# A change to a kernel

A Trainium2 kernel in raw Bass. Each change is traced through the code before it is run; then its result is given, and at the end why.

## The inputs

From the reference program:

~~~python
D_MODEL = 1024
BATCH = 1
SEQ = 256
DEPTH = 1
POOL_WIDTH = D_MODEL // 2
POOL_WINDOWS = (2, 4, 8, 16)
POOL_GROUPS = len(POOL_WINDOWS)
POOL_GC = POOL_WIDTH // POOL_GROUPS
HEAD_DIM = 64
ATTN_HEADS = (D_MODEL // 2) // HEAD_DIM
ATTN_WIDTH = ATTN_HEADS * HEAD_DIM
MOBA_BLOCK = 256
MOBA_TOPK = 3
QUERY_CHUNK = 64
ROPE_THETA = 500000.0
ROT_DIM = HEAD_DIM // 4
N_BRANCH = 2
IN_WIDTH = 2 * POOL_WIDTH + 4 * ATTN_WIDTH + N_BRANCH * D_MODEL
EPS = 1e-6
D_MIX = D_MODEL
RET_HEADS = 4
RET_DK = 128
RET_DV = 128
RET_CHUNK = 128
NSA_HEADS = 8
NSA_KV_GROUPS = 2
NSA_HPG = NSA_HEADS // NSA_KV_GROUPS
NSA_DH = 64
CMP_LEN = 32
CMP_STRIDE = 16
CMP_HID = 256
SEL_BLOCK = 64
SEL_TOPN = 16
WINDOW = 512
Q_BLOCK = 128
FORCED_SCORE = 1e9
ROPE_THETA_2 = 10000.0
PEER_HEADS = 8
PEER_NKEYS = 128
PEER_EXPERTS = PEER_NKEYS * PEER_NKEYS
PEER_TOPK = 16
PEER_DQ = 256
PEER_DHALF = PEER_DQ // 2
PEER_TOK_BLOCK = 128
NORM_EPS = 1e-6
KV_COLS = NSA_KV_GROUPS * NSA_DH
def setup_inputs(seed=0):
    out = dict(first_inputs(seed))
    for name, value in second_inputs(seed + 1).items():
        if name != "x":
            out[name + "_2"] = value
    return out
def setup_inputs(seed=0):
    import zlib
    import numpy as np
    out = dict(_drawn_inputs(seed))
    spreads = {}
    factors = {'b_ada': 8.0,
     'g_norm': 5.375,
     'pool_scale': 4.367,
     'b_ada_2': 3.038,
     'g_norm_mix_2': 7.641,
     'pe_cmp_k_2': 8.0,
     'pe_cmp_v_2': 7.079,
     'w_cmp_k1_2': 3.254,
     'b_cmp_k1_2': 8.0,
     'w_cmp_k2_2': 3.15,
     'b_cmp_v1_2': 40.959,
     'g_norm_ffn_2': 6.717,
     'g_norm_final_2': 7.839}
    for name, (base, spread) in spreads.items():
        noise = np.random.default_rng([zlib.crc32(name.encode()), seed]).standard_normal(out[name].shape)
        drawn = base * np.exp(spread * noise) if base else spread * noise
        out[name] = __import__('jax').numpy.asarray(drawn.astype(out[name].dtype))
    for name, factor in factors.items():
        out[name] = (out[name] * factor).astype(out[name].dtype)
    return out
~~~

## The kernel

This version passes the check below. Parts that the changes do not touch are left out, as marked.

~~~python
from contextlib import ExitStack
import numpy as np
import concourse.bass as bass
from concourse import mybir
F32 = mybir.dt.float32
F32R = mybir.dt.float32r
U32 = mybir.dt.uint32
ALU = mybir.AluOpType
ACT = mybir.ActivationFunctionType
AX = mybir.AxisListType.X
P = 128
T = 256
NT = T // P
D = 1024
C = D // P
EPS = 1e-6
ROOT_D = 32.0
PANEL = C * 512
SLOTS = 4
H = 8
NEG = -1e30
LOWEST = -3e38
NCMP = 15
# ... lines 24 to 29 stand in the diff
REP = P // FEW
NB = TD // BATCH
J0 = 44
STAGE = 8
ROW_BUFFERS = 6
TAKE = 8
SUM_COLUMN = [8 + 7 * k // 4 for k in range(FEW)]
EARLY_ROW = [100 + 2 * k for k in range(ROW_BUFFERS)]
ROW_COLUMN = [SUM_COLUMN[k] + 1 for k in range(FEW - ROW_BUFFERS)]
TAKE_COLUMN = [1 + k // 2 for k in range(TAKE)]
TAKE_COLUMN += [SUM_COLUMN[TAKE * (k // TAKE - 1)] + 1 + k % TAKE for k in range(TAKE, FEW)]
FOLD_COLUMN = 122
LATE_ORDER = [(1, 0), (1, 1), (0, 0), (0, 1)]
TAIL_ROWS = [(0, 0, FEW, 0), (0, FEW, 0, 1), (1, 0, 0, 0), (1, FEW, FEW, 1)]
LAST_BATCH = P - 4
GATE_LOAD = [10 + 16 * k for k in range(4)]
GATE_SUM = [20 + 16 * k for k in range(4)]
GATE_ROW = [48, 80]
GATE_ADD = [54, 86]
UP_SPLIT = 4
GS_GROUP = 2
POOL_UP = []
DVE_UP = list(range(P))
# ... lines 53 to 62 left out
STREAM += [("in2", 5, PANEL, "pe"), ("in2b", None, C * 280, "pe"), ("in2", 4, PANEL, "pe"),
# ... lines 64 to 80 left out
def ada_after(order, done):
    out = []
    while done[0] < len(ADA) and ADA[done[0]] < order:
        out.append(ADA[done[0]])
        done[0] += 1
    return out
def steps():
# ... lines 88 to 147 left out
    out.extend(("sum", last, c) for c in range(4, C))
# ... lines 149 to 237 left out
HIGH_AT = [("hT3", 0), ("G", 14336), ("G", 7168), ("hT3", 0), ("G", 14336), ("G", 7168), ("G", 12288)]
HIGH_AT += [(("hT3", 0), ("G", 14336), ("G", 2048))[k % 3] for k in range(13)]
HIGH_AT += [("ring", 1536), ("hT3", 0), ("G", 9216), ("ring", 1536)]
HIGH_AT += [("hT3", 0), ("G", 7168), ("ring", 1536), ("G", 12288)]
HIGH_AT += [("G", 2048), ("G", 7168), ("G", 12800), ("ring", 1536), ("G", 5120), ("ring", 5632)]
HIGH_AT += [("G", 2048), ("G", 7168), ("ring", 1536), ("hT3", 0), ("G", 7168), ("ring", 1536), ("hT3", 0), ("G", 7168)]
HIGH_AT += [("G", 2048), ("G", 5120), ("hT3", 0), ("ring", 5632)]
# ... lines 245 to 292 left out
    pack = lambda xs: np.ascontiguousarray(np.concatenate([np.asarray(x, f) for _, x in xs], 1))
    offsets = {}
    for xs in (parts, keep):
        at = 0
        for name, x in xs:
            offsets[name] = (at, x.shape[1])
            at += x.shape[1]
    return pack(parts), pack(keep), np.ascontiguousarray(band.reshape(P, -1), dtype=f), offsets
def program(nc, d, out):
    offsets = d["offsets"]
    with ExitStack() as ctx:
        address = {}
        def sb(name, cols):
            address[name] = (nc.sbuf_base + 31) // 32 * 32
            return ctx.enter_context(nc.sbuf_tensor(name, [P, cols], F32))
        sem = lambda name: ctx.enter_context(nc.semaphore(name))
        G = sb("G", P * T)
        ring = sb("ring", (RAW + 2 * SPLIT) * D)
        x = sb("x", NT * D)
        hT3 = sb("hT3", C * T)
        rows = sb("rows", 3 * D)
        gateA, gfin, gateB = (rows[:, k * D:(k + 1) * D] for k in range(3))
        n_tab, n_keep = d["tab"].shape[1], d["keep"].shape[1]
# ... lines 316 to 321 stand in the diff
        gs_r = over("gs_r", "x", 0, 2 * GS_GROUP * (2 * TD + FEW))
        wq_high_r = over("wq_high_r", "G", TMP + 9216, 3 * HALF)
        wq_low_r = over("wq_low_r", "G", 0, TMP)
        places = {place: over(f"{place[0]}_{place[1]}_r", place[0], place[1] + (TMP if place[0] == "G" else 0), HALF)
                  for place in dict.fromkeys(HIGH_AT + SPLIT_ROWS)}
        w_both_r = over("w_both_r", "x", D + 2 * T, 2 * T)
        hot_r = over("hot_r", "tab", 0, 6 * BATCH * P)
        split_r = over("split_r", "ring", RAW * D, 2 * SPLIT * D)
        h_high_r, h_low_r = over("h_high_r", "rows", 0, C * T), over("h_low_r", "hT3", 0, C * T)
        def view(tensor, off, *dims):
            n = int(np.prod(dims))
            v = tensor[:, off:off + n]
            if len(dims) == 1:
                return v
            names = "abcd"[:len(dims)]
            sizes = {names[k]: dims[k] for k in range(1, len(dims))}
            return v.rearrange(f"p ({' '.join(names)}) -> p {' '.join(names)}", **sizes)
        def table(name, *dims):
            at, n = offsets[name]
            return view(keep if name in ("ident", "iota", "ones", "lane") else tab, at, *(dims or (n,)))
        slot = [view(G, k * PANEL, PANEL) for k in range(SLOTS)]
        tmp = lambda off, *dims: view(G, TMP + off, *dims)
        rtm = lambda off, *dims: view(ring, off, *dims)
        ident, ones = table("ident"), table("ones")
        rope1 = table("rope1", 2, NT, 8)
        ropeR = table("ropeR", 2, NT, 64)
        ropeN = table("ropeN", 2, NT, 32)
        decay = table("decay", 4, 3 * P)
        mask = table("mask")
        cmpadd, cmpok = table("cmpadd", NT, NCMP), table("cmpok", NT, NCMP)
        acc = [view(tab, n_tab + 512 * k, 512) for k in range(2)]
        gate2 = view(tab, offsets["decay"][0], D)
        xv = view(x, 0, NT, D)
        hT = [tmp(0, C, T), tmp(0, C, T), tmp(5120, C, T)]
        x0_high, x0_low = (view(places[p], 0, C, T) for p in SPLIT_ROWS[:2])
        x1_high, x1_low = (view(places[p], 0, C, T) for p in (("ring", 3584), ("G", 0)))
        up_high = [view(places["ring", 5632], 1024 * k, 4, T) for k in range(2)]
        up_rows_low = [view(places["G", 0], 1024 * k, 4, T) for k in range(2)]
        mT_high = [view(places[p], 0, C, T) for p in (("G", 5120), ("ring", 3584))]
        mT_low = [view(places[p], 0, C, T) for p in (("ring", 5632), ("G", 0))]
        xn = [tmp(12288, NT, D), tmp(9216, NT, D), tmp(9216, NT, D)]
        row = view(G, TMP + 2048, 512)[0:1, :]
# ... lines 364 to 371 left out
        pbuf = [rtm(384 * k, 384) for k in range(2)] + [rows[:, 0:384]]
# ... lines 373 to 380 left out
        kv_twice = view(hT3, 0, 4, NT, 2 * P)
# ... lines 382 to 394 left out
        def col(*dims):
            n = int(np.prod(dims))
            v = view(small, s_at[0], *dims)
# ... lines 398 to 417 left out
        v16, i16u = tmp(8192, NT, 16, K16), tmp(8704, NT, 16, K16)
        cand = tmp(9728, H, K16, K16)
        eq = tmp(11776, H, K16, K16)
        tv = tmp(13824, H, K16)
        tju = tmp(13952, H, K16)
        taf = tmp(14208, 2, H, K16)
        sel3 = tmp(14464, 3, NT, P)
        sm8 = tmp(15232, H)
        stage = tmp(15360, 2, STAGE, FEW)
        row_buffer = [tmp(8192 + k * D, D) for k in range(ROW_BUFFERS)]
        few = tmp(14336, D)
        flat = view(tab, 6 * BATCH * P, P)
        row_id, z_id, row_w, row_z = (view(tab, 6 * BATCH * P + P + FEW * k, FEW) for k in range(4))
        O1 = [view(hot_r, 512 * k, BATCH, P) for k in range(2)]
        O2 = [view(hot_r, 1024 + 1024 * k, BATCH, 2, P) for k in range(2)]
        picks = view(x, D, 2, T)
        w_low = [view(x, 512 * k, BATCH, P) for k in range(2)]
        w_both = view(w_both_r, 0, 2, T)
        gate_half = view(tab, 0, 4, 512)
        gate_acc = [view(tab, 2048 + 512 * k, 512) for k in range(2)]
        gs = [view(gs_r, GS_GROUP * (2 * TD + FEW) * k, GS_GROUP, 2 * TD + FEW) for k in range(2)]
        raw = view(ring, 0, RAW, D)
# ... lines 440 to 445 stand in the diff
        z_few = nc.dram_tensor("z_few", (P, P, FEW), F32, kind="Internal").ap()
        z_cells = z_few.rearrange("i j (f o) -> (i j f) o", o=1)
        up_rows = d["up"].rearrange("j i d -> (j i) d")
        iota = table("iota")
        pair = [None] + [ctx.enter_context(nc.psum_tensor(f"banks{2 * b}", [P, 1024], F32)) for b in (1, 2)]
        ps = [ctx.enter_context(nc.psum_tensor(f"bank{b}", [P, 512], F32)) for b in (0, 1, 6, 7)]
        ps = ps[0:2] + [pair[1 + b // 2][:, (b % 2) * 512:(b % 2) * 512 + 512] for b in range(4)] + ps[2:4]
        wpair = [view(pair[1 + b], 0, BATCH, 2, P) for b in range(2)]
        row_sum = pair[1][:, :]
        full = [sem(f"bank{b}_full") for b in range(6)]
        freed = [sem(f"bank{b}_freed") for b in range(6)]
        panel_in = [[sem(f"panel_in{k}_{half}") for half in range(2)] for k in range(SLOTS)]
        first_in = sem("first_in")
        row_full, row_copied, row_cols, start_cols = sem("row_full"), sem("row_copied"), sem("row_cols"), sem("start_cols")
        squares = sem("squares")
        x_turned = sem("x_turned")
        x_added, xg_ready, squares_b = sem("x_added"), sem("xg_ready"), sem("squares_b")
        consts_in, tables_in, band_in = sem("consts_in"), sem("tables_in"), sem("band_in")
        gateA_in, w2_in = sem("gateA_in"), sem("w2_in")
        x_in, twice_ready = sem("x_in"), sem("twice_ready")
        acc_ready = sem("acc_ready")
        dve_chain = sem("dve_chain")
        var_ready, rstd_ready, xn_ready = sem("var_ready"), sem("rstd_ready"), sem("xn_ready")
        c2_exp, half_set = sem("c2_exp"), sem("half_set")
        mod_ready = sem("mod_ready")
        smax, sexp, snorm = sem("smax"), sem("sexp"), sem("snorm")
        pv_done = sem("pv_done")
        o_freed, ret_merged, stats_done = sem("o_freed"), sem("ret_merged"), sem("stats_done")
        y_ready, y_pool_ready = sem("y_ready"), sem("y_pool_ready")
        merged_ready = sem("merged_ready")
        x_ready, kc_cleared, ret_normed = sem("x_ready"), sem("kc_cleared"), sem("ret_normed")
        blk_ready, cmp_ready, cmpe, cmpp = sem("blk_ready"), sem("cmp_ready"), sem("cmpe"), sem("cmpp")
        ret_copied = sem("ret_copied")
        ret_p, ret_done, gn_var, gn_rstd = sem("ret_p"), sem("ret_done"), sem("gn_var"), sem("gn_rstd")
        sel_ready = sem("sel_ready")
        wexp, wexp_in = sem("wexp"), sem("wexp_in")
        selT_full = sem("selT_full")
        raw_in = [sem(f"raw_in{k}") for k in range(RAW)]
        high_ready, low_ready = sem("high_ready"), sem("low_ready")
        up_low_dve, up_low_pool = sem("up_low_dve"), sem("up_low_pool")
# ... lines 486 to 491 stand in the diff
        split_high, split_low, split_low_dve, split_part = (sem(f"split_{k}") for k in ("high", "low", "low_dve", "part"))
        up_high_ready, m_high_ready = sem("up_high_ready"), sem("m_high_ready")
        x1_high_ready, x1_low_ready = sem("x1_high_ready"), sem("x1_low_ready")
        h_high_ready, h_low_ready = sem("h_high_ready"), sem("h_low_ready")
        col_done, gelu_done = sem("col_done"), sem("gelu_done")
        picks_copied, w_added, w_low_copied = sem("picks_copied"), sem("w_added"), sem("w_low_copied")
        x_saved, x_reloaded = sem("x_saved"), sem("x_reloaded")
        hot_ready, w_full = sem("hot_ready"), sem("w_full")
        w_done, w_copied, z_done = sem("w_done"), sem("w_copied"), sem("z_done")
        gs_high, gs_low = sem("gs_high"), sem("gs_low")
        gate_in, gate_step, gate_full = sem("gate_in"), sem("gate_step"), sem("gate_full")
        sum_done, gated, y2_ready, squares2 = sem("sum_done"), sem("gated"), sem("y2_ready"), sem("squares2")
        out_ready, stored = sem("out_ready"), sem("stored")
        ring_free = sem("ring_free")
        def head_buffer(hh):
            return hh % 2 if hh < H else hh % 3
        def bank_to_fill(eng, s):
            b, _, before, _ = USE[s]
            if before:
                eng.wait_ge(freed[b], before)
            return ps[b]
        def bank_full(ins, s):
# ... lines 514 to 550 left out
        def unit_views(k):
            n, half = UNITS[k]
            at = (n % SLOTS) * PANEL
            if STREAM[n][0] in ("poolup", "attnup"):
                cols = slice(half * 512, (half + 1) * 512)
                raw_half, low = (view(v, at, 4, D)[:, :, cols] for v in (G, wq_low_r))
                words = HALF
            else:
                words = STREAM[n][2] // 2
                raw_half, low = (view(v, at + half * words, 4, words // 4) for v in (G, wq_low_r))
            high = view(places[HIGH_AT[k]], 0, 4, words // 4)
# ... lines 562 to 576 left out
        def wq_half(h):
# ... lines 578 to 580 left out
            high = view(wq_high_r, ((h + 1) % 3) * HALF, HALF)
            return n, slot[n % SLOTS][:, part], high, view(wq_low_r, at, HALF)
        def with_weights(j):
            return BATCH * sum(column < j for column in KEEP_COLUMN)
        def late_columns(j):
            return sum(with_weights(k) > 0 for k in range(j + 1))
# ... lines 587 to 597 left out
        def _(sp):
# ... lines 599 to 625 left out
            for n in range(RAW, 2 * P):
# ... lines 627 to 632 left out
                if RAW + STAGE - 1 <= n < P + RAW and (n - RAW + 1) % STAGE == 0:
                    m = (n - RAW + 1) // STAGE - 1
                    sp.wait_ge(gelu_done, STAGE * (m + 1))
                    sp.dma_start(z_few[:, m * STAGE:(m + 1) * STAGE, :], stage[:, m % 2]).then_inc(z_stored[m % 2], 16)
# ... lines 637 to 644 left out
            sp.wait_ge(col_done, P + 64)
# ... lines 646 to 657 left out
        def _(pool):
# ... lines 659 to 699 left out
            def take(k):
                m = k // TAKE
                if k == 0:
                    for half in range(2):
                        pool.wait_ge(z_stored[half], 16 * (P // STAGE // 2))
# ... lines 705 to 728 left out
        def _(act):
# ... lines 730 to 734 left out
            for t in range(NT):
                nc.scalar.activation(xn[0][:, t, :], xv[:, t, :], ACT.Copy, scale=rstd[:, t:t + 1]).then_inc(xn_ready, 1)
            act.wait_ge(row_full, 1)
            nc.scalar.activation(row, ps[6][0:1, :], ACT.Copy).then_inc(row_copied, 1)
# ... lines 739 to 747 left out
            def x0_high_part(t, half):
                evacuated(act, ("xT", 0, t, half))
                c, tok = slice(4 * half, 4 * half + 4), slice(t * P, (t + 1) * P)
                nc.scalar.activation(x0_high[:, c, tok], hT[0][:, c, tok], ACT.Copy).then_inc(x0_high_ready, 1)
            def unit_high(k):
# ... lines 753 to 763 left out
                nc.scalar.activation(high, raw_half, ACT.Copy).then_inc(split_high, 1)
            def expert_high(n):
                act.wait_ge(raw_in[n % RAW], 16 * (n // RAW + 1))
                nc.scalar.activation(split_parts(n)[:, 0, :], raw[:, n % RAW, :], ACT.Copy).then_inc(high_ready, 1)
            def query_high(h):
# ... lines 769 to 775 left out
                nc.scalar.activation(high, raw_half, ACT.Copy).then_inc(wq_high, 1)
            for s in STEPS:
# ... lines 778 to 781 left out
                elif kind == "xT" and s[1] > 0:
# ... lines 783 to 786 left out
                    dst, ready = (x1_high, x1_high_ready) if b == 1 else (h_high, h_high_ready)
# ... lines 788 to 809 left out
                elif kind == "xout":
                    act.wait_ge(rstd_ready, 3)
                    for t in range(NT):
                        nc.scalar.activation(xv[:, t, :], xg[:, t, :], ACT.Copy, scale=r_pair[:, t, 0:1]).then_inc(x_ready, 1)
                elif kind == "twice":
                    k, which = s[1], (0, 1, 2, 4)[(2, 0, 1, 3)[s[1]]]
                    for t in range(NT):
# ... lines 817 to 819 left out
                        nc.scalar.activation(dst, src.unsqueeze(2).to_broadcast([P, 2, 2, 64]), ACT.Copy).then_inc(twice_ready, 1)
                elif kind == "proj":
# ... lines 822 to 824 left out
                    elif name == "in1" and i in (4, 0):
                        src = bank_read(act, s)
                        dst = v_nat if i == 4 else u_nat
                        bank_free(nc.scalar.activation(dst[:, t, :], src[:, :], ACT.Copy), s)
                    elif name == "in1" and i in (5, 1):
# ... lines 830 to 832 left out
                        bank_free(nc.scalar.activation(z[:, t, :], src[:, :], ACT.Copy, scale=0.5), s)
# ... lines 834 to 840 left out
                    elif name == "in2" and i == 2:
                        src = bank_read(act, s)
                        bank_free(nc.scalar.activation(v_nat[:, t, :], src[:, :], ACT.Copy), s)
                    elif name == "in2" and i == 3:
                        src = bank_read(act, s)
                        nc.scalar.activation(eza[:, t, :], src[:, :], ACT.Tanh, scale=0.5)
                        bank_free(nc.scalar.activation(za[:, t, :], src[:, :], ACT.Copy, scale=0.5), s)
                elif kind == "qkT" or kind == "rT":
                    src = bank_read(act, s)
                    dst = qkT[:, s[1], :, s[2] * P:(s[2] + 1) * P]
                    bank_free(nc.scalar.activation(dst, src[:, :].rearrange("p (c n) -> p c n", c=4), ACT.Copy), s)
                elif kind == "nqT":
                    src = bank_read(act, s)
                    dst = nqT[:, :, s[1] * P:(s[1] + 1) * P]
                    bank_free(nc.scalar.activation(dst, src[:, :].rearrange("p (c n) -> p c n", c=4), ACT.Copy), s)
                elif kind == "kvT":
                    src = bank_read(act, s)[:, :].rearrange("p (g n) -> p g n", g=2)
                    dst = kvT[:, s[1], :, :]
                    if s[1] < 2:
                        nc.scalar.activation(dst[0:64, :, :], src[0:64, :, :], ACT.Copy)
                        ins = nc.scalar.activation(dst[64:P, :, 0:T - 1], src[64:P, :, 1:T], ACT.Copy)
                    else:
                        ins = nc.scalar.activation(dst, src, ACT.Copy)
# ... lines 864 to 866 left out
                elif kind == "pT":
# ... lines 868 to 871 left out
                    bank_free(nc.scalar.activation(ptbuf[hh % 2], src[:, 0:384], ACT.Copy), s)
                elif kind == "poolT":
                    src = bank_read(act, s)
                    bank_free(nc.scalar.activation(dT[:, 2 * s[1]:2 * s[1] + 2, :],
                                                   src[:, :].rearrange("p (g n) -> p g n", g=2), ACT.Copy), s)
                elif kind in ("oT", "upT"):
                    src = bank_read(act, s)
                    dst = up_high[1 if kind == "oT" else 0][:, :, s[1] * P:(s[1] + 1) * P]
                    nc.scalar.activation(dst, src[:, :].rearrange("p (c n) -> p c n", c=4), ACT.Copy).then_inc(up_high_ready, 1)
                elif kind == "mT":
# ... lines 882 to 884 left out
                    nc.scalar.activation(dst, src[:, :].rearrange("p (c n) -> p c n", c=4), ACT.Copy).then_inc(m_high_ready, 1)
# ... lines 886 to 888 left out
                elif kind == "retC":
                    act.wait_ge(ret_done, 4)
                    for t in range(NT):
                        nc.scalar.activation(merged[1][:, t, 0:512], ps[4 + t][:, :], ACT.Copy).then_inc(ret_copied, 1)
                elif kind == "hid":
                    src = bank_read(act, s)[0:2 * NCMP, 0:2 * P].rearrange("p (c n) -> p c n", c=2)
                    bank_free(nc.scalar.activation(hid_nat[0:2 * NCMP, s[1]], src, ACT.Copy), s)
# ... lines 896 to 901 left out
                elif kind == "cmpK":
                    src = bank_read(act, s)
                    act.wait_ge(kc_cleared, 1)
                    for odd in range(2):
                        rows = slice(64 * odd, 64 * odd + 64)
                        ins = nc.scalar.activation(kcT[rows, :, odd, :],
                                                   src[rows, 0:30].rearrange("p (g n) -> p g n", g=2), ACT.Copy)
                    bank_free(ins, s)
                elif kind == "cmpV":
                    src = bank_read(act, s)
                    bank_free(nc.scalar.activation(vcomp[0:NCMP, :, :], src[0:NCMP, 0:128]
                                                   .rearrange("p (g e) -> p g e", g=2), ACT.Copy), s)
# ... lines 914 to 916 left out
                elif kind == "cmpT":
                    src = bank_read(act, s)
                    bank_free(nc.scalar.activation(pcT[:, s[1], :], src[:, 0:P], ACT.Copy), s)
                elif kind == "peerq":
                    if s[1] % 2 == 0 and s[1] < 6:
                        for h in (s[1] + 2, s[1] + 3):
                            query_high(h)
                    elif s[1] == 6:
                        for n in range(SPLIT):
                            expert_high(n)
                    src = bank_read(act, s)
                    bank_free(nc.scalar.activation(qpT[:, 2 * s[1]:2 * s[1] + 2, :],
                                                   src[:, :].rearrange("p (g n) -> p g n", g=2), ACT.Copy), s)
                elif kind == "peers":
                    src = bank_read(act, s)
                    t, part = divmod(s[1], 4)
                    bank_free(nc.scalar.activation(s_all[:, t, 4 * part:4 * part + 4, :],
                                                   src[:, :].rearrange("p (g n) -> p g n", g=4), ACT.Copy), s)
                if kind == "wout":
                    _, b, half, t = s
                    k, c = 4 * b + 2 * t + half, slice(half * 512, (half + 1) * 512)
                    act.wait_ge(x_added, k + 1)
                    ins = nc.scalar.activation(xn[1][:, t, c], xv[:, t, c], ACT.Square, accum_out=sqx[:, t, half:half + 1])
                    if b == 0:
                        act.wait_ge(xg_ready, k + 1)
                        ins = nc.scalar.activation(ps[4 + 2 * half + t][:, :], xg[:, t, c], ACT.Square, accum_out=sqg[:, t, half:half + 1])
                    ins.then_inc(squares_b, 1)
                if s == ("proj", "in2", 4, 1):
# ... lines 945 to 951 stand in the diff
                    nc.scalar.activation(zbuf[:, 0:done], src[:, 0:done], ACT.Gelu_apprx_tanh)
                if done < TD:
                    nc.scalar.activation(Gv[:, j, done:TD], src[:, done:TD], ACT.Gelu_apprx_tanh)
                if j % STAGE == 0 and m >= 2:
                    act.wait_ge(z_stored[m % 2], 16 * (m // 2))
                ins = nc.scalar.activation(stage[:, m % 2, j % STAGE, :], src[:, TD:T], ACT.Gelu_apprx_tanh)
                ins.then_inc(gelu_done, 1)
            def copy_low(m):
                act.wait_ge(w_full, m + 1)
                if m >= 2:
                    act.wait_ge(w_added, m - 1)
                nc.scalar.activation(w_low[m % 2], wpair[m % 2][:, :, 1, :], ACT.Copy).then_inc(w_low_copied, 1)
            def keep_weights(m):
                act.wait_ge(w_added, m + 1)
                lo = before_weights(m)
                src = wpair[m % 2][:, :, 0, :].rearrange("p t j -> p j t")
# ... lines 968 to 973 stand in the diff
                if j == J0 - 2:
                    act.wait_ge(x_saved, 16)
                    act.wait_ge(selT_full, 1)
                    nc.scalar.activation(w_both[:, 0, :], pick[2], ACT.Copy).then_inc(picks_copied, 1)
                    nc.scalar.activation(picks, ps[4][:, :].rearrange("p (r t) -> p r t", r=2), ACT.Copy).then_inc(picks_copied, 1)
                if j == J0 - 4:
                    act.wait_ge(wexp_in, 1)
                    nc.scalar.activation(sel3[:, 2], sel3[:, 2], ACT.Exp).then_inc(wexp, 1)
                    nc.scalar.activation(dummy[:, 2:3], ones[:, 0:1], ACT.Gelu_apprx_tanh)
                if j in BATCH_COLUMN:
                    copy_low(BATCH_COLUMN.index(j))
                if j in KEEP_COLUMN:
                    keep_weights(KEEP_COLUMN.index(j))
            act.wait_ge(w_done, NB)
            for n in range(P):
                if n < SPLIT:
                    act.wait_ge(col_done, P - SPLIT + n + 1)
                else:
                    act.wait_ge(col_done, P + max(n - UP_SPLIT + 1, 0))
                expert_high(P + n)
                if n % GS_GROUP == 0:
                    k, part = n // GS_GROUP, slice(n, n + GS_GROUP)
                    if k >= 2:
                        act.wait_ge(col_done, P + GS_GROUP * (k - 1))
                    if late_columns(n + GS_GROUP - 1):
                        act.wait_ge(z_done, late_columns(n + GS_GROUP - 1))
                    nc.scalar.activation(gs[k % 2][:, :, 0:TD], Gv[:, part, :], ACT.Copy)
                    nc.scalar.activation(gs[k % 2][:, :, TD:TD + FEW], Gv[:, part, 0:FEW], ACT.Copy).then_inc(gs_high, 1)
            act.wait_ge(few_added, 2)
            for half in range(2):
                c = slice(half * 512, (half + 1) * 512)
                act.wait_ge(sum_done, half + 1)
                nc.scalar.activation(few[0:FEW, c], ps[6 + half][FEW:P, :], ACT.Copy).then_inc(few_moved, 1)
# ... lines 1007 to 1012 left out
        def _(pe_):
# ... lines 1014 to 1029 left out
            def make_row():
                w = slot[ROWS[0] % SLOTS].rearrange("p (c n) -> p c n", c=C)
                for half in range(2):
                    wait_panel(pe_, ROWS[0], (half,))
                    for c in range(4 * half, 4 * half + 4):
                        ins = mm(ps[6][0:1, :], c1[:, c:c + 1], w[:, c, :], start=(c == 0), stop=(c == C - 1))
# ... lines 1036 to 1060 left out
            def products(k, outs, x_high, x_low, chunk, x_ready, thirds=(0, 1, 2)):
                _, w_high, w_low = unit_views(k)
                begins, ends = chunk == 0, UNIT_END[k] in STEPS
                if 0 in thirds:
                    pe_.wait_ge(split_high, k + 1)
                    x_ready(0)
                    for o, tok, _ in outs:
                        for c in range(4):
                            mm(o, x_high[:, chunk + c, tok], w_high[:, c, :], start=(begins and c == 0), stop=False,
                               skip_group_check=True)
                if 1 in thirds:
                    x_ready(1)
                    for o, tok, _ in outs:
                        for c in range(4):
                            mm(o, x_low[:, chunk + c, tok], w_high[:, c, :], start=False, stop=False, skip_group_check=True)
# ... lines 1076 to 1078 left out
                for o, tok, step in outs:
                    for c in range(4):
                        ins = mm(o, x_high[:, chunk + c, tok], w_low[:, c, :], start=False, stop=(ends and c == 3),
                                 skip_group_check=True)
# ... lines 1083 to 1086 left out
            def row_high(units, o, tok, x_high, x_ready):
                for k in units:
# ... lines 1089 to 1092 left out
                    for c in range(4):
                        mm(o, x_high[:, 4 * half + c, tok], w_high[:, c, :], start=(half == 0 and c == 0), stop=False,
                           skip_group_check=True)
                    wait_low(pe_, k)
                    for c in range(4):
                        mm(o, x_high[:, 4 * half + c, tok], w_low[:, c, :], start=False, stop=False, skip_group_check=True)
            def row_low(units, o, tok, x_low, x_ready):
                for k in units:
# ... lines 1101 to 1103 left out
                    for c in range(4):
                        ins = mm(o, x_low[:, 4 * half + c, tok], w_high[:, c, :], start=False, stop=(half == 1 and c == 3),
                                 skip_group_check=True)
# ... lines 1107 to 1118 left out
            for s in STEPS:
# ... lines 1120 to 1230 left out
                elif kind == "pv":
# ... lines 1232 to 1247 left out
                    mm(ps[6][:, cols], pt[:, 0:P], v[0], start=first, stop=last, skip_group_check=True)
                    mm(ps[7][:, cols], pt[:, P:2 * P], v[0], start=first, stop=False, skip_group_check=True)
                    mm(ps[7][:, cols], pt[:, 2 * P:3 * P], v[1], start=False, stop=last, skip_group_check=True)\
                        .then_inc(pv_done, 1)
                elif kind == "poolT":
# ... lines 1253 to 1258 left out
                    for k in range(2):
                        g = 2 * half + k
                        mm(bank[:, k * T:(k + 1) * T], u_nat[:, 0, g * P:(g + 1) * P], band[:, 0, g, :],
                           start=True, stop=False, skip_group_check=True)
                        ins = mm(bank[:, k * T + P:(k + 1) * T], u_nat[:, 1, g * P:(g + 1) * P], band[:, 1, g, P:T],
                                 start=False, stop=True, skip_group_check=True)
# ... lines 1265 to 1381 left out
                elif kind == "retO":
# ... lines 1383 to 1389 left out
                    mm(ps[4][:, c], r[:, 0:P], v_nat[:, 0, c], start=True, stop=True, skip_group_check=True)
                    mm(ps[5][:, c], r[:, P:T], v_nat[:, 0, c], start=True, stop=False, skip_group_check=True)
                    mm(ps[5][:, c], r[:, T:3 * P], v_nat[:, 1, c], start=False, stop=True, skip_group_check=True)\
# ... lines 1393 to 1398 left out
                elif kind == "cmpO":
# ... lines 1400 to 1402 left out
                    mm(ps[6 + t][:, :], pcT[:, t, :], vbd.rearrange("p h e -> p (h e)"), start=False, stop=False,
                       skip_group_check=True)
                elif kind == "peerq":
# ... lines 1406 to 1410 left out
                    for half in range(2):
# ... lines 1412 to 1416 left out
                        for g, (o, q) in enumerate(outs):
                            for c in range(4):
                                mm(o, high[:, c, q], h_high[:, 4 * half + c, :], start=(half == 0 and c == 0 and g % 2 == 0),
                                   stop=False, skip_group_check=True)
                        pe_.wait_ge(wq_low, h + 1)
                        for o, q in outs:
                            for c in range(4):
                                mm(o, low[:, c, q], h_high[:, 4 * half + c, :], start=False, stop=False, skip_group_check=True)
                        pe_.wait_ge(h_low_ready, 1 + half)
                        for g, (o, q) in enumerate(outs):
                            for c in range(4):
                                ins = mm(o, high[:, c, q], h_low[:, 4 * half + c, :], start=False, stop=(half == 1 and c == 3),
                                         skip_group_check=True)
                            if half == 1 and g % 2 == 1:
                                bank_full(ins, ("peerq", k + g // 2))
                            elif g == 3:
                                ins.then_inc(wq_done, 1)
                elif kind == "peers":
                    t, part = divmod(s[1], 4)
                    w = wait_panel(pe_, AT[("subkeys", None)])[:, 0:2048].rearrange("p (g n) -> p g n", g=16)
                    bank = bank_to_fill(pe_, s)
                    for g in range(4):
                        if t == 0 and g % 2 == 0:
                            evacuated(pe_, ("peerq", 2 * part + g // 2))
                        ins = mm(bank[:, g * P:(g + 1) * P], qpT[:, 4 * part + g, t * P:(t + 1) * P], w[:, 4 * part + g, :],
                                 start=True, stop=True)
                    bank_full(ins, s)
            for b in range(6):
                pe_.wait_ge(freed[b], freed_count[b])
            pe_.wait_ge(o_freed, 4)
            def down(j):
                w = [wsplit[:, j % SPLIT, part, :].rearrange("p (c i) -> p c i", c=C) for part in range(2)]
# ... lines 1449 to 1461 stand in the diff
                if m >= 2:
                    pe_.wait_ge(w_done, m - 1)
                    pe_.wait_ge(w_copied, m - 1)
                for t in range(BATCH):
                    ins = mm(wpair[m % 2][:, t, :, :], O1[m % 2][:, t, :], O2[m % 2][:, t, :, :], start=True, stop=True)
                ins.then_inc(w_full, 1)
            pe_.wait_ge(h_high_ready, 1)
            pe_.wait_ge(h_low_ready, 1)
            for j in range(P):
                if j == J0 - 2:
                    pe_.wait_ge(sel_ready, 1)
                    for k in range(3):
                        for t in range(NT):
                            ins = nc.tensor.transpose(pick[k][:, t * P:(t + 1) * P], sel3[:, k, t, :], ident)
                    ins.then_inc(selT_full, 1)
                down(j)
                if j in BATCH_COLUMN:
                    weights(BATCH_COLUMN.index(j))
            def up_parts(n):
                g, w = gs[n // GS_GROUP % 2][:, n % GS_GROUP, :], split_parts(P + n)
                first, both, first_low = g[:, FEW:TD], g[:, TD:TD + 2 * FEW], g[:, TD + 2 * FEW:2 * TD + FEW]
                halves = [(half, slice(half * 512, (half + 1) * 512)) for half in range(2)]
                return first, both, first_low, w, halves
            def up(n):
# ... lines 1486 to 1488 left out
                for half, cols in halves:
                    mm(ps[4 + half][:, :], first, w[:, 0, cols], start=(n == 0), stop=False, skip_group_check=True)
# ... lines 1491 to 1493 left out
                for half, cols in halves:
                    mm(ps[6 + half][:, :], both, w[:, 0, cols], start=(n == 0), stop=False, skip_group_check=True)
                for half, cols in halves:
                    mm(ps[4 + half][:, :], first_low, w[:, 0, cols], start=False, stop=False, skip_group_check=True)
                wait_up_low(pe_, n)
                for half, cols in halves:
                    mm(ps[4 + half][:, :], first, w[:, 1, cols], start=False, stop=False, skip_group_check=True)
                for half, cols in halves:
                    ins = mm(ps[6 + half][:, :], both, w[:, 1, cols], start=False, stop=False, skip_group_check=True)
                ins.then_inc(col_done, 1)
# ... lines 1504 to 1507 left out
            def last_up(n):
# ... lines 1509 to 1513 left out
                for half, cols in halves:
                    mm(ps[6 + half][:, :], both, w[:, 0, cols], start=False, stop=False, skip_group_check=True)
                    mm(ps[6 + half][:, :], both, w[:, 1, cols], start=False, stop=True, skip_group_check=True).then_inc(sum_done, 1)
                for half, cols in halves:
                    mm(ps[4 + half][:, :], first, w[:, 0, cols], start=False, stop=False, skip_group_check=True)
                    mm(ps[4 + half][:, :], first_low, w[:, 0, cols], start=False, stop=False, skip_group_check=True)
                    mm(ps[4 + half][:, :], first, w[:, 1, cols], start=False, stop=True, skip_group_check=True).then_inc(sum_done, 1)
# ... lines 1521 to 1524 left out
        def _(dve):
# ... lines 1526 to 1563 left out
            def ada(s):
# ... lines 1565 to 1572 left out
                for c in range(C):
                    sum_step(n, k, c, part, a)
            def sum_step(n, k, c, part, a):
                w = wait_panel(dve, n, (2 * c // C,)).rearrange("p (c n) -> p c n", c=C)
# ... lines 1577 to 1579 left out
                else:
                    ins = stt(out=a if c == C - 1 else part, in0=w[:, c, :], scalar=cc[:, c:c + 1], in1=part,
                              op0=ALU.mult, op1=ALU.add)
                if c < C - 1:
# ... lines 1584 to 1678 left out
            for s in STEPS:
# ... lines 1680 to 1745 left out
                elif kind == "sum":
# ... lines 1747 to 1751 left out
                    if c == C - 1:
# ... lines 1753 to 1918 left out
            for half in range(2):
# ... lines 1920 to 1923 left out
                tt(h_low[:, c, :], hT[2][:, c, :], h_high[:, c, :].bitcast(F32), ALU.subtract).then_inc(h_low_ready, 1)
# ... lines 1925 to 1928 left out
            def top16(*several):
                done = [0] * len(several)
                for step in range(5):
                    lo = slice(0, 8) if step < 3 else slice(8, 16)
                    for k, (values, best, where) in enumerate(several):
                        if step:
                            dve.wait_ge(dve_chain, done[k])
# ... lines 1936 to 1941 left out
                        done[k] = mark(ins)
                dve.wait_ge(dve_chain, done[-1])
# ... lines 1944 to 2002 left out
                              in1=w_both[:, :, tok:tok + 1].bitcast(F32).to_broadcast([P, 2, P]), op0=ALU.is_equal, op1=ALU.mult)
                ins.then_inc(hot_ready, 1)
            def add_low(m):
                dve.wait_ge(w_low_copied, m + 1)
                high = wpair[m % 2][:, :, 0, :]
                tt(high, high, w_low[m % 2], ALU.add).then_inc(w_added, 1)
            def weigh(m):
                dve.wait_ge(w_copied, m + 1)
                hi = before_weights(m)
                g = Gv[:, 0:hi, m * BATCH:(m + 1) * BATCH]
                tt(g, wpair[m % 2][:, :, 0, :].rearrange("p t j -> p j t")[:, 0:hi, :], g, ALU.mult).then_inc(w_done, 1)
            def gate_sum(step):
                c, k = step % C, step // C
                w, scale = gate_half[:, c % 4, :], sc2[:, c:c + 1]
                if step % 4 == 0:
                    dve.wait_ge(gate_in, 16 * (step // 4 + 1))
                if c == 0:
                    ts(gate_acc[k], w, scale, None, ALU.mult).then_inc(gate_step, 1)
                else:
                    dve.wait_ge(gate_step, step)
                    stt(out=gate_acc[k], in0=w, scalar=scale, in1=gate_acc[k], op0=ALU.mult, op1=ALU.add).then_inc(gate_step, 1)
            def weigh_late(j):
# ... lines 2025 to 2033 stand in the diff
                    add_low(BATCH_COLUMN.index(j))
                if j in KEEP_COLUMN:
                    weigh(KEEP_COLUMN.index(j))
                if j in BATCH_COLUMN and BATCH_COLUMN.index(j) + 2 < NB:
                    build(BATCH_COLUMN.index(j) + 2)
            def add_row(k):
                b, m = k % ROW_BUFFERS, k // TAKE
                if k % TAKE == 0:
                    part = slice(k, k + TAKE)
                    dve.wait_ge(z_taken[m % 2], 16 * TAKE * (m // 2 + 1))
                    dve.wait_ge(few_named, 3 * REP)
                    tt(row_w[:, part], row_w[:, part], row_z[:, part], ALU.mult).then_inc(few_weighed, 1)
                    dve.wait_ge(few_weighed, m + 1)
                dve.wait_ge(row_fetched[b], 16 * (k // ROW_BUFFERS + 1))
                if k == 0:
                    ins = ts(row_sum, row_buffer[b], row_w[:, 0:1], None, ALU.mult)
                else:
                    dve.wait_ge(row_used, k)
                    ins = stt(out=row_sum, in0=row_buffer[b], scalar=row_w[:, k:k + 1], in1=row_sum, op0=ALU.mult, op1=ALU.add)
                ins.then_inc(row_used, 1)
            for n in range(P):
                if n % GS_GROUP == 0:
                    k = n // GS_GROUP
                    g = gs[k % 2]
                    dve.wait_ge(gs_high, k + 1)
                    tt(g[:, :, TD + FEW:2 * TD + FEW], Gv[:, n:n + GS_GROUP, :], g[:, :, 0:TD].bitcast(F32), ALU.subtract)\
                        .then_inc(gs_low, 1)
                if n in DVE_UP:
                    w = split_parts(P + n)
                    dve.wait_ge(high_ready, P + n + 1)
                    tt(w[:, 1, :], raw[:, n % RAW, :], w[:, 0, :].bitcast(F32), ALU.subtract).then_inc(up_low_dve, 1)
# ... lines 2065 to 2115 left out
def kernel(**inputs):
# ... lines 2117 to 2126 left out
    arrays = {
# ... lines 2128 to 2149 left out
        "down": a["peer_down_2"][0].reshape(P, P, C, P).transpose(1, 3, 2, 0).reshape(P, P, -1),
# ... lines 2151 to 2162 left out
~~~

## The check

Each version is built for the chip and then run in the instruction-level simulator with its race detector on. The run must end, and the outputs must be finite and agree with the reference within bounds. A version can fail by a data race, a semaphore race, a deadlock, NaN or inf, wrong values, a read of memory that it has not written, or a refusal by the build. The simulator fills memory that was never written with NaN and refuses most reads of bytes that still belong to an earlier tile.

## Change 1, to the kernel above

~~~diff
--- before.py
+++ after.py
@@ -24,6 +24,7 @@
 K16 = 16
 RAW = 4
 SPLIT = 2
+JOINED = 46
 BATCH = 4
 FEW = 64
 TD = T - FEW
@@ -316,6 +317,7 @@
         tab = sb("tab", n_tab + 1024)
         keep = sb("keep", n_keep)
         small = sb("small", 744)
+        z_low = sb("z_low", T)[:, :]
         TMP = SLOTS * PANEL
         HALF = PANEL // 2
         over = lambda name, first, off, cols: nc.alloc_sbuf_tensor_at(name, [P, cols], F32R, offset=address[first] + 4 * off)
@@ -440,6 +442,7 @@
         wsplit = view(split_r, 0, SPLIT, 2, D)
         h_high = view(h_high_r, 0, C, T)
         h_low = view(h_low_r, 0, C, T)
+        h_both = view(over("h_both_r", "hT3", 0, 2 * C * T), 0, 2, C, T)
         up_split = [wsplit[:, 0], wsplit[:, 1], view(h_high_r, 0, 2, D), view(h_low_r, 0, 2, D)]
         x_back, gfin2, fin = view(G, 0, NT, D), view(G, 2 * D, D), view(G, 4 * D, NT, D)
         Gv = view(G, 0, P, TD)
@@ -486,6 +489,7 @@
         few_named, few_weighed, row_used = sem("few_named"), sem("few_weighed"), sem("row_used")
         row_fetched = [sem(f"row_fetched{k}") for k in range(ROW_BUFFERS)]
         z_stored, z_taken = ([sem(f"{name}{k}") for k in range(2)] for name in ("z_stored", "z_taken"))
+        low_summed, z_low_moved, z_joined = sem("low_summed"), sem("z_low_moved"), sem("z_joined")
         few_moved, few_added, gate_added = sem("few_moved"), sem("few_added"), sem("gate_added")
         wq_high, wq_low, wq_done = sem("wq_high"), sem("wq_low"), sem("wq_done")
         x0_high_ready, x0_low_ready = sem("x0_high_ready"), sem("x0_low_ready")
@@ -945,7 +949,9 @@
                     act.dma_start(w2k, d["w2k"]).then_inc(w2_in, 16)
                     act.dma_start(w2v, d["w2v"]).then_inc(w2_in, 16)
             def gelu(j):
-                src, done, m = ps[j % 2][:, 0:T], with_weights(j), j // STAGE
+                src, done, m = ps[j % 2][:, 0:T] if j < JOINED else ps[j % 2][:, T:2 * T], with_weights(j), j // STAGE
+                if j >= JOINED:
+                    act.wait_ge(z_joined, j - JOINED + 1)
                 if done:
                     if with_weights(j - 1):
                         act.wait_ge(z_done, late_columns(j - 1))
@@ -968,6 +974,11 @@
                 nc.scalar.activation(Gv[:, lo:P, m * BATCH:(m + 1) * BATCH], src[:, lo:P, :], ACT.Copy).then_inc(w_copied, 1)
             nc.scalar.activation(dummy[:, 3:4], ones[:, 0:1], ACT.Gelu_apprx_tanh)
             for j in range(P):
+                if j >= JOINED:
+                    act.wait_ge(low_summed, j - JOINED + 1)
+                    if j > JOINED:
+                        act.wait_ge(z_joined, j - JOINED)
+                    nc.scalar.activation(z_low, ps[j % 2][:, 0:T], ACT.Copy).then_inc(z_low_moved, 1)
                 act.wait_ge(col_done, j + 1)
                 expert_high(j + SPLIT) if j + SPLIT < P else None
                 gelu(j)
@@ -1449,13 +1460,18 @@
                 if j >= 2:
                     pe_.wait_ge(gelu_done, j - 1)
                 pe_.wait_ge(high_ready, j + 1)
-                o = ps[j % 2][:, 0:T]
+                o = ps[j % 2][:, 0:T] if j < JOINED else ps[j % 2][:, T:2 * T]
                 for c in range(C):
-                    mm(o, w[0][:, c, :], h_high[:, c, :], start=(c == 0), stop=False)
-                    mm(o, w[0][:, c, :], h_low[:, c, :], start=False, stop=False)
+                    if j < JOINED:
+                        mm(o, w[0][:, c, :], h_high[:, c, :], start=(c == 0), stop=False)
+                        mm(o, w[0][:, c, :], h_low[:, c, :], start=False, stop=False)
+                    else:
+                        ins = mm(ps[j % 2][:, :], w[0][:, c, :], h_both[:, :, c, :], start=(c == 0), stop=False, skip_group_check=True)
+                if j >= JOINED:
+                    ins.then_inc(low_summed, 1)
                 pe_.wait_ge(low_ready, j + 1)
                 for c in range(C):
-                    ins = mm(o, w[1][:, c, :], h_high[:, c, :], start=False, stop=(c == C - 1))
+                    ins = mm(o, w[1][:, c, :], h_high[:, c, :], start=False, stop=(c == C - 1), skip_group_check=(j >= JOINED))
                 ins.then_inc(col_done, 1)
             def weights(m):
                 pe_.wait_ge(hot_ready, m + 1)
@@ -2025,9 +2041,16 @@
                 dve.wait_ge(gelu_done, j + 1)
                 g = Gv[:, j, 0:with_weights(j)]
                 tt(g, zbuf[:, 0:with_weights(j)], g, ALU.mult).then_inc(z_done, 1)
+            def join(j):
+                dve.wait_ge(col_done, j + 1)
+                dve.wait_ge(z_low_moved, j - JOINED + 1)
+                z = ps[j % 2][:, T:2 * T]
+                tt(z, z, z_low, ALU.add).then_inc(z_joined, 1)
             for m in range(2):
                 build(m)
             for j in range(J0, P):
+                if j >= JOINED:
+                    join(j)
                 if with_weights(j):
                     weigh_late(j)
                 if j in BATCH_COLUMN:
~~~

### Trace

1. The diff, hunk by hunk.
- Constant `JOINED = 46`.
- New SBUF tensor `z_low`, [128, 256] fp32, 1 KiB per partition.
- `h_both`: an F32R view at the address of `hT3`, `2 * C * T` = 4096 words, shaped (2, C, T).
- Semaphores `low_summed`, `z_low_moved`, `z_joined`.
- `gelu(j)` reads `ps[j % 2][:, T:2 * T]` for j ≥ 46, after `z_joined`.
- ACT loop: for j ≥ 46, waits on `low_summed` and `z_joined`, then copies `ps[j % 2][:, 0:T]` to `z_low`.
- `down(j)`: for j ≥ 46, eight 512-column matmuls on `h_both`, an increment of `low_summed`, then the `w[1]` matmuls into columns 256:512.
- DVE `join(j)`: adds `z_low` into `ps[j % 2][:, T:2 * T]`.

2. Layout of `h_both`. `hT3 = sb("hT3", C * T)` is 2048 words, 8192 bytes, a multiple of 32, and `rows = sb("rows", 3 * D)` follows at once. Does index 0 give the low part and index 1 the high part? `h_low_r` lies over `"hT3", 0` and `h_high_r` over `"rows", 0`, each 2048 words. So `h_both[:, 0]` covers the bytes of `h_low` and `h_both[:, 1]` those of `h_high`. The view ends 2048 words into the 3072 of `rows`, inside allocated memory. The writers use the names `h_low_r` and `h_high_r`; no line writes under `h_both_r`. The bytes themselves are written before `down(46)`: earlier columns wait on `h_high_ready` and `h_low_ready`. How the simulator treats a read under a second name is not printed, and the Trainium skill does not say. This stays an open possibility.

3. Operand legality. `h_both[:, :, c, :]` is [128, 2, 256], step 2048 words between the halves, within the partition and far below the 16-bit step limit. 512 moving columns give 512 fp32 outputs, exactly one 2 KiB bank. `join` has one PSUM tensor input (`z`) and one SBUF input (`z_low`), with a 4-byte write into PSUM: allowed for VectorE. The ACT copy goes PSUM to SBUF in fp32. Space grows by 1 KiB; the total cannot be formed, since `n_tab` and `n_keep` are left out.

4. Arithmetic for j = 46, bank `ps[0]`. With `start=(c == 0)` the first matmul clears the written-bits of the whole bank and writes all 512 columns. After c = 7, columns 0:256 hold w_high·h_low and columns 256:512 hold w_high·h_high. The second loop, `start=False`, adds w_low·h_high into `o` = columns 256:512, whose bits are set. `join` adds the low sum. The three terms equal those of the old code. At j = 48 the `start` overwrites the VectorE-written data, so no stale sum survives. `pick` is defined in lines left out; whether it shares banks 0 and 1 cannot be seen, and its printed use is at j = 42, before 46.

5. Semaphore counts. `low_summed` rises once per j ≥ 46, from PE only: 1 at j = 46, 35 at j = 80, 82 at j = 127. ACT waits for `j - JOINED + 1`, the same numbers. `z_low_moved` (ACT only) and `z_joined` (DVE only) count alike; the DVE loop `range(J0, P)` starts at 44 and so covers 46 to 127. Each has a single in-order incrementer, so each wait is met by one definite instruction.

6. Reuse of the single `z_low`. Can the copy for j+1 overwrite it before `join(j)` has read it? `if j > JOINED: act.wait_ge(z_joined, j - JOINED)`: at j = 47 it waits for 1, which is `join(46)`; at j = 127 for 81, which is `join(126)`. The read side is held by `dve.wait_ge(z_low_moved, j - JOINED + 1)`. Both directions are ordered.

7. Bank reuse two columns later. `down(48)` waits `gelu_done` ≥ 47, the end of `gelu(46)`, which itself waited `z_joined` ≥ 1, after `join(46)` and after the copy. PE therefore reopens bank 0 only when ACT and DVE have left it. `join(46)` against `gelu(46)` on columns 256:512 is ordered by `act.wait_ge(z_joined, j - JOINED + 1)`.

8. The ACT copy against the second matmul loop. Can ACT read bank `j % 2` while PE still writes it? At j = 46 the copy has one new guard: `act.wait_ge(low_summed, 1)`. That increment sits on the last matmul of the first loop. PE then goes on:
`pe_.wait_ge(low_ready, j + 1)`
`ins = mm(o, w[1][:, c, :], h_high[:, c, :], start=False, ...)` for c = 0..7, into `ps[0][:, 256:512]`.
Between the increment and these eight matmuls PE waits on `low_ready` only; `z_low_moved` is waited on by DVE alone. On the ACT side, `act.wait_ge(col_done, j + 1)` stands after the copy, so the copy has seen only `col_done` ≥ 46, from the trip before, which is the end of `down(45)` in bank 1. Could `low_ready` ≥ 47 carry the order? Its producer is left out; the high part for column 46 is made by `expert_high(46)` in ACT trip 44, two trips before the copy, and no printed line ties `low_ready` to the copy. So the ACT read of columns 0:256 and the PE writes to columns 256:512 start from the same event and nothing orders them. Both cover all 128 partitions of one bank. The Trainium skill, "PSUM — Partial Sum Buffer", states that two different engines on one bank and quadrant collide even at disjoint columns, that the hardware does not arbitrate, and that guarding has to be by bank and quadrant, not by address. The bytes are disjoint, but the bank conflict is there at j = 46, j = 80, j = 127 and every column between.

9. Deadlock. ACT trip j now needs `join(j)` before `gelu(j)`. `join(j)` needs `col_done` ≥ j+1, the copy, and DVE's trip j−1: `weigh_late(j-1)` needs `gelu(j-1)`; `add_low` and `weigh` need `copy_low` and `keep_weights` of ACT trip j−1; all precede the copy in ACT order. `keep_weights` in trip j waits `w_added` from an earlier DVE trip, where it follows that trip's `join` and `weigh_late`, both free once that trip's `gelu` is done. `build(0)`, `build(1)` and the top-16 work precede DVE's loop and need ACT trips 40 and 42, earlier than 46. `down(j)` needs `expert_high(j)` from trip j−2. No cycle appears in the printed lines; the producer of `low_ready` is left out.

10. Weighing. Values, counts, `z_low` reuse and bank reuse close on printed lines. The read under the name `h_both_r` and the 1 KiB of space are possibilities that rest on unseen behaviour. The unordered pair of step 8 is present on every schedule, first at column 46 in bank 0. A pass would need a detector that goes by bytes only; the check counts PSUM bank conflicts among data races. The forecast is a data race between the `z_low` copy and the `w[1]` matmuls.

Verdict before the run: it fails with a data race (chance of passing: 17 in 100).

### Result

The version read memory that it had not written, or went out of bounds.

~~~text
RuntimeError: Attempt to read data for sbuf tensor h_both_r_69 (id: 35) accessed memory that's potentially conflicting with
  - h_high_r_67 (line 323, 
~~~

## Trying a fix

The simulator refuses a read of `h_both_r_69` because its bytes conflict with `h_high_r_67`. That tensor's line is 323, and the message is cut after it. ACT writes the high half through `h_high`, a view of `h_high_r`; DVE writes the low half through `h_low`, a view of `h_low_r`. From column 46 `down` reads both through `h_both`. Change 1's `h_both` line allocates a third tensor that nothing writes, so earlier waits cannot make the read legal. Writers and readers need one tensor: `h_low` and `h_high` become its two halves, without another copy. `up_split` keeps its names, being written afresh later through them. Step 8's separate bank conflict also needs curing: PE must wait for the `z_low` copy before the `w[1]` matmuls.

~~~diff
--- before.py
+++ after.py
@@ -441,7 +441,8 @@
         raw = view(ring, 0, RAW, D)
         wsplit = view(split_r, 0, SPLIT, 2, D)
-        h_high = view(h_high_r, 0, C, T)
-        h_low = view(h_low_r, 0, C, T)
-        h_both = view(over("h_both_r", "hT3", 0, 2 * C * T), 0, 2, C, T)
+        h_both_r = over("h_both_r", "hT3", 0, 2 * C * T)
+        h_high = view(h_both_r, C * T, C, T)
+        h_low = view(h_both_r, 0, C, T)
+        h_both = view(h_both_r, 0, 2, C, T)
         up_split = [wsplit[:, 0], wsplit[:, 1], view(h_high_r, 0, 2, D), view(h_low_r, 0, 2, D)]
         x_back, gfin2, fin = view(G, 0, NT, D), view(G, 2 * D, D), view(G, 4 * D, NT, D)
@@ -1470,4 +1471,5 @@
                 if j >= JOINED:
                     ins.then_inc(low_summed, 1)
+                    pe_.wait_ge(z_low_moved, j - JOINED + 1)
                 pe_.wait_ge(low_ready, j + 1)
                 for c in range(C):
~~~

All three views now name one tensor at unchanged addresses, so the refused read meets bytes written under its own name. The added PE wait uses the copy's matching count. That copy needs `low_summed` and, after column 46, the preceding `z_joined`; neither needs the present column's `w[1]` matmuls, so no cycle appears. No space is added. Remaining risks are a left-out use of the old names and a later fault hidden by this refusal. Chance of passing: 80 in 100.

The patched version passed the check.

The run confirms that both halves under one tensor lift the refusal, at unchanged addresses; nothing was run on a chip. The added wait orders the copy before the `w[1]` matmuls and gives up their overlap; no run tested it alone. Naming one tensor changes no address, so that part only satisfies the check; the wait is the part that changes what a chip would do. That the conflict was there without it rests on the producer of `low_ready`, left out. "PE must wait" is too strong: ACT's `act.wait_ge(col_done, j + 1)`, moved above the copy, would also order them. That `up_split` is written afresh rests on `split_parts`, left out.

## Why change 1 failed

The rule that decides the case comes from the check's description and the message: most reads may not take bytes that still belong to an earlier tile. Before the change, `down` read each half under the tensor through which it had been written. By the code the bytes were already written and waited for, so only the checker objects. Step 8's overlap, by the Trainium skill, "PSUM — Partial Sum Buffer", could collide on a chip.

The trace in hindsight. Step 2 stood on the fault, "no line writes under `h_both_r`", and left it open: "How the simulator treats a read under a second name is not printed". The check's description states that most reads of bytes still belonging to an earlier tile are refused. The printed code also showed the convention: DVE reads the high part as `h_high[:, c, :].bitcast(F32)`, under its writer's tensor.

Step 10 then called this a possibility resting "on unseen behaviour" and ranked step 8 first. The order is the reverse: the `h_both` read is the first matmul of `down(46)`, while `low_summed` rises only on the eighth, so the copy cannot start earlier. Step 10 also said that "the check counts PSUM bank conflicts among data races"; the check's description does not state that. No run tests it: the first stopped before the copy, and the patched version orders the two accesses.

One correction to step 2: the printed waits on `h_high_ready` and `h_low_ready` stand before the column loop (the one on `h_low_ready` also in the `peerq` step), not in "earlier columns". The counts in steps 5 to 8 hold on recount.

To carry over. When a change lays a new tensor over addresses that other tensors occupy, find for the bytes of each read the tensor through which they were last written; where it is another one, the simulator refuses most such reads even if the bytes are right. Rank that refusal against other faults by which instruction executes first.
